# A change to a kernel

A Trainium2 kernel in raw Bass. Each change is traced through the code before it is run; then its result is given, and at the end why.

## The inputs

From the reference program:

~~~python
D_MODEL = 2048
BATCH = 1
SEQ = 256
DEPTH = 2
N_MIXERS = 2
POOL_WINDOWS = (2, 4, 8, 16)
N_POOL_GROUPS = 4
POOL_GROUP_DIM = D_MODEL // N_POOL_GROUPS
ATTN_PATTERNS = ((128, 1), (512, 4), (2048, 16))
N_ATTN_GROUPS = 3
HEAD_DIM = 128
N_SLOTS = 8
GROUP_WIDTH = N_SLOTS * HEAD_DIM
QKV_WIDTH = 3 * N_ATTN_GROUPS * GROUP_WIDTH
BLOCK = 128
N_TOTAL_HEADS = N_ATTN_GROUPS * N_SLOTS
D_FF = 4 * D_MODEL
LN_EPS = 1e-5
DEEPNORM_ALPHA = (2 * DEPTH) ** 0.25
DEEPNORM_BETA = (8 * DEPTH) ** -0.25
N_POOL_LAYERS = (DEPTH + 1) // 2
N_ATTN_LAYERS = DEPTH // 2
DEPTH_2 = 1
MIX_WIDTH = D_MODEL
SSM_WIDTH = MIX_WIDTH // 2
SSM_GROUP = 16
SSM_GROUPS = SSM_WIDTH // SSM_GROUP
SSM_STATE = 64
DT_MIN = 1e-3
DT_MAX = 1e-1
QK_NOPE_DIM = 128
QK_ROPE_DIM = 64
V_HEAD_DIM = 128
MLA_WIDTH = MIX_WIDTH - SSM_WIDTH
MLA_HEADS = MLA_WIDTH // V_HEAD_DIM
Q_LORA_RANK = D_MODEL // 4
KV_LORA_RANK = D_MODEL // 8
ROPE_THETA = 10000.0
Q_BLOCK = 128
CONV_WIDTH = 3
RMS_EPS = 1e-6
def setup_inputs(seed=0):
    out = dict(first_inputs(seed))
    for name, value in second_inputs(seed + 1).items():
        if name != "x":
            out[name + "_2"] = value
    return out
def setup_inputs(seed=0):
    import zlib
    import numpy as np
    out = dict(_drawn_inputs(seed))
    spreads = {}
    factors = {'attn_norm_w_2': 3.322,
     'ssm_lambda_re_2': 200.0,
     'ssm_lambda_im_2': 32.088,
     'ssm_log_dt_2': 35.856,
     'ssm_b_re_2': 44.576,
     'ssm_b_im_2': 45.088,
     'ssm_c_re_2': 44.448,
     'ssm_c_im_2': 44.68,
     'ssm_b_glu_2': 3.357}
    for name, (base, spread) in spreads.items():
        noise = np.random.default_rng([zlib.crc32(name.encode()), seed]).standard_normal(out[name].shape)
        drawn = base * np.exp(spread * noise) if base else spread * noise
        out[name] = __import__('jax').numpy.asarray(drawn.astype(out[name].dtype))
    for name, factor in factors.items():
        out[name] = (out[name] * factor).astype(out[name].dtype)
    return out
~~~

## The kernel

This version passes the check below. Parts that the changes do not touch are left out, as marked.

~~~python
from contextlib import ExitStack
import concourse.bass as bass
from concourse import mybir
F32 = mybir.dt.float32
F32R = mybir.dt.float32r
I32 = mybir.dt.int32
ALU = mybir.AluOpType
ACT = mybir.ActivationFunctionType
AX = mybir.AxisListType
P = 128
T = 256
D = 2048
DT = D // P
# ... lines 14 to 17 left out
CW = 2048
# ... lines 19 to 28 left out
PAD = 16
# ... lines 30 to 33 left out
SCAN_DVE = 12
# ... lines 35 to 66 left out
CONSTS = (("ident", P), ("causal", 384), ("slope", 24), ("twin", P),
          ("count", 4 * PAD), ("freq", 1), ("turns", 1), ("quarter", 1), ("right", 1), ("sign", 1), ("ln_eps", 1), ("rms_eps", 1), ("gated_eps", 1))
# ... lines 69 to 90 left out
X_PARTS = ((0, 2), (2, 4), (4, 8), (8, 12), (12, 16))
# ... lines 92 to 94 left out
WITH_X = {0: 0, 2: 1, 4: 2, 6: 3, 8: 4}
# ... lines 96 to 112 left out
class Steps:
    def __init__(self, eng, sem):
        self.eng, self.sem, self.n, self.it, self.per = eng, sem, 0, None, 0
# ... lines 116 to 118 left out
    def settle(self):
        if self.it is None:
            self.eng.wait_ge(self.sem, self.n)
        else:
            self.eng.wait_ge(self.sem, self.it * self.per + self.n)
    def enter(self, it, per):
        self.it, self.per, self.start = it, per, self.n
    def leave(self, times):
        assert self.n - self.start == self.per, (self.n - self.start, self.per)
        self.it = None
        self.n = self.start + self.per * times
def build(nc, x_t, x_rows, gain_rows, weights, ssm_compact, ssm_skip, features, consts, dist_table, ssm_lam, positions, out):
    with ExitStack() as ctx:
        def sem(name):
            return ctx.enter_context(nc.semaphore(name))
# ... lines 134 to 170 left out
        x_in = at("x_in", 32, [P, DT, T])
# ... lines 172 to 184 left out
        u_pad = at("u_pad", 48, [P, 4, 4, PAD + T])
        pool_turns = at("pool_turns", 88, [P, 2, 512])
        win_a = at("win_a", 65, [P, 4, PAD + T])
        win_b = at("win_b", 69.25, [P, 4, PAD + T])
# ... lines 189 to 244 left out
        mla_hi = at("mla_hi", 73, [P, 8, T], F32R)
        mla_lo = at("mla_lo", 81, [P, 8, T], F32R)
        ps = ctx.enter_context(nc.psum_tensor("ps", [P, 8, 512], F32))
        drive_dram = nc.dram_tensor("drive_tables", (PAIRS, P, 2 * P), F32, kind="Internal").ap()
        read_dram = nc.dram_tensor("read_tables", (PAIRS, P, 3 * P), F32, kind="Internal").ap()
        def half(bank, h):
            return ps[:, bank, h * T:(h + 1) * T]
        def block_ps(b):
            return ps[:, 2 * b:2 * b + 2, :].rearrange("p b (h t) -> p (b h) t", t=T)
        def wait_used(eng, q, s=SLOTS - 1):
            eng.wait_ge(chunk_used, q * SLOTS + (SLOTS + s + 1))
        def up_quad(q0, g, per):
            return q0 if isinstance(g, int) and g == 0 else g * per + (q0 - 1)
        def m_buf(slot, a, b):
            return m_io[:, slot % 2, a:b, :].rearrange("p a t -> p (a t)")
        def fcol(name, i):
            return feat[:, bass.ds(FEAT[name] + i, 1)]
        def ccol(name, a=0, n=None, rows=P):
            n = dict(CONSTS)[name] - a if n is None else n
            return const[0:rows, CONST[name] + a:CONST[name] + a + n]
        landed = [sem(f"landed{i}") for i in range(SLOTS)]
# ... lines 266 to 272 stand in the diff
        tail_done, tok_var, tok_std, tok_xc, tok_turned, tok_y, x_scaled, row_used = (
            sem(n) for n in ("tail_done", "tok_var", "tok_std", "tok_xc", "tok_turned", "tok_y", "x_scaled", "row_used"))
        rows_landed = {n: sem("rows_landed_" + n) for n in ("mix0", "mlp0", "mix1", "mlp1", "final")}
        rows_biased, rows_squared, first_rstd = sem("rows_biased"), sem("rows_squared"), sem("first_rstd")
        block_free = sem("block_free")
        final_gained, final_rstd, final_scaled = sem("final_gained"), sem("final_rstd"), sem("final_scaled")
        down_free = sem("down_free")
        up_made, up_turned, up_moved = sem("up_made"), sem("up_turned"), sem("up_moved")
        rows_made, rows_staged, rows_turned = sem("rows_made"), sem("rows_staged"), sem("rows_turned")
        hidden_ready, hidden_hi, hidden_lo = sem("hidden_ready"), sem("hidden_hi"), sem("hidden_lo")
        conv_start, conv_done, sig_ready = sem("conv_start"), sem("conv_done"), sem("sig_ready")
        pad_ready, summed, pooled, pooled_hi, pooled_lo = (sem(n) for n in ("pad_ready", "summed", "pooled", "pooled_hi", "pooled_lo"))
        y_hi, y_lo, powers_ready = sem("y_hi"), sem("y_lo"), sem("powers_ready")
        norm_sq, norm_var, norm_std, norm_y, norm_hi, norm_lo = (
            sem(n) for n in ("norm_sq", "norm_var", "norm_std", "norm_y", "norm_hi", "norm_lo"))
        qk_made, qk_turned, qk_moved, v_ready = (sem(n) for n in ("qk_made", "qk_turned", "qk_moved", "v_ready"))
        scores_done, shift_ready, exp_done, prob_ready = sem("scores_done"), sem("shift_ready"), sem("exp_done"), sem("prob_ready")
        turned, turned_copied, head_done, head_hi, head_lo = (sem(n) for n in ("turned", "turned_copied", "head_done", "head_hi", "head_lo"))
        compact_landed, skip_landed, job_ready, job_turned, job_lags, job_copied, lags_copied, inner_ready, reads_stored, drive_stored, inner_stored = (
            sem(n) for n in ("compact_landed", "skip_landed", "job_ready", "job_turned", "job_lags", "job_copied", "lags_copied",
                             "inner_ready", "reads_stored", "drive_stored", "inner_stored"))
# ... lines 294 to 297 left out
            sem(n) for n in ("drive_done", "state_copied", "scan_done", "scan_rest_done", "y_done", "y_ready"))
        x_tail_free, mla_sq, mla_var, mla_root = sem("x_tail_free"), sem("mla_sq"), sem("mla_var"), sem("mla_root")
        ssm_sq, ssm_var, ssm_root, ssm_high, ssm_low, y_other = (sem(n) for n in ("ssm_sq", "ssm_var", "ssm_root", "ssm_high", "ssm_low", "y_other"))
        gelu_ready, gelu_hi_ready, gelu_lo_ready, glu_sig, gated = (
            sem(n) for n in ("gelu_ready", "gelu_hi_ready", "gelu_lo_ready", "glu_sig", "gated"))
        v_made, v_copied = sem("v_made"), sem("v_copied")
        m_q, m_q_copied, m_kv_copied, k_wave_ready, rope_done, rope_ready, m_score, m_shift, m_exp, m_prob, m_turned, m_pt, m_out, m_out_copied = (
            sem(n) for n in ("m_q", "m_q_copied", "m_kv_copied", "k_wave_ready", "rope_done", "rope_ready", "m_score", "m_shift", "m_exp", "m_prob",
                             "m_turned", "m_pt", "m_out", "m_out_copied"))
        act_steps, dve_steps, pool_steps = sem("act_steps"), sem("dve_steps"), sem("pool_steps")
        source = {"q": [(block_free, 2 + BLOCK["proj"] + 3)], "kv": [(block_free, 2 + BLOCK["proj"] + 4)]}
        def norm_tmp(name):
            return {"q": q_tmp, "kv": kv_tmp}[name][:]
        def norm_ps(name):
            return half({"q": 0, "kv": 1}[name], 0)
        def down_ps(nb):
            return ps[:, 4 + 2 * (nb % 2):6 + 2 * (nb % 2), :]
        def fill_bank(kind, nb):
            n = FILL[kind, nb]
            return 0 if n == 5 else 2 if n >= 6 and n % 2 == 0 else 6
        def rows_of(a, nb):
# ... lines 319 to 324 stand in the diff
        def scan_hop(eng, step, tmp, pairs, n, prev, cur, level, m):
            a, b = (tmp[:, i, 0:2 * n * m].rearrange("p (r s b) -> p r s b", r=2, s=n) for i in range(2))
            re = hop[:, level, 0:1, pairs].unsqueeze(3).to_broadcast([P, 2, n, m])
            cross = hop[:, level, 1:3, pairs].unsqueeze(3).to_broadcast([P, 2, n, m])
            step(eng.tensor_tensor(a, prev, re, ALU.mult))
            step(eng.tensor_tensor(b, prev[:, ::-1], cross, ALU.mult))
            step.settle()
            step(eng.tensor_tensor(a, a, b, ALU.add))
            step.settle()
            step(eng.tensor_tensor(cur, cur, a, ALU.add))
            step.settle()
        def scan_steps(eng, step, tmp, first, n, j0, j1):
            pairs = slice(first, first + n)
            sv = scan_view(pairs)
            for j in range(j0, j1):
                scan_hop(eng, step, tmp, pairs, n, sv[:, :, :, j - 1], sv[:, :, :, j], 0, 8)
        def scan_levels(eng, step, tmp, first, n):
            pairs = slice(first, first + n)
            ends = scan_view(pairs)[:, :, :, ROUND - 1]
            for level in range(3):
                d = 1 << level
                scan_hop(eng, step, tmp, pairs, n, ends[:, :, :, 0:8 - d], ends[:, :, :, d:8], 1 + level, 8 - d)
        def scan_carry(eng, step, tmp, first, n):
# ... lines 348 to 350 left out
            for r, (pa, pb, o) in enumerate(((pow_re, pow_im, ALU.subtract), (pow_im, pow_re, ALU.add))):
                tgt = sv[:, r, :, 0:m, 1:8]
                step(eng.tensor_tensor(fa, pa[:, pairs, 0:m].unsqueeze(3).to_broadcast(shape),
                                       sv[:, 0, :, m, 0:m].unsqueeze(2).to_broadcast(shape), ALU.mult))
                step(eng.tensor_tensor(fb, pb[:, pairs, 0:m].unsqueeze(3).to_broadcast(shape),
                                       sv[:, 1, :, m, 0:m].unsqueeze(2).to_broadcast(shape), ALU.mult))
                step.settle()
                step(eng.tensor_tensor(tgt, tgt, fa, ALU.add))
                step.settle()
                step(eng.tensor_tensor(tgt, tgt, fb, o))
                step.settle()
        def scan_shift(eng, step, first, n):
            pairs = slice(first, first + n)
            step(eng.memset(state[:, :, pairs, 0:1], 0.0))
            step(eng.tensor_copy(state[:, :, pairs, 1:8], state[:, :, pairs, 8 * ROUND:8 * ROUND + 7]))
            step.settle()
        def times(eng, step, tmp, re, nim, re0, nim0, f_re, f_im, f_nim):
            for out_, fa, fb in ((re, f_re, f_im), (nim, f_nim, f_re)):
                step(eng.tensor_tensor(out_, re0, fa, ALU.mult))
                step(eng.tensor_tensor(tmp, nim0, fb, ALU.mult))
                step.settle()
                step(eng.tensor_tensor(out_, out_, tmp, ALU.add))
                step.settle()
        def copy_y(op, hf, n, rest, low=None):
            a, k = n // 4, n % 4
            banks, tiles = (slice(4, 6), slice(0, 4)) if hf == 0 else (slice(6, 7), slice(4, 6)) if (rest if low is None else low) else (slice(7, 8), slice(6, 8))
            src = ps[32 * k:32 * k + 32, banks, :].rearrange("p n (c a x) -> p (n c) a x", c=2, a=4)[:, :, a].rearrange(
                "p c (j b) -> p c j b", j=ROUND)
            dst = y_mix[32 * a:32 * a + 32, tiles, :].rearrange("p c (b j k) -> p c k j b", j=ROUND, k=STEP)[:, :, k]
            return op(dst, src, *rest)
        @block.sync
        def _(sp):
            def load(q, s, width=CW):
# ... lines 384 to 400 stand in the diff
                    for s in range(SLOTS):
                        load(q, s, widths[s])
            def load_row(name):
                sp.dma_start(row[name][:], gain_rows[ROWS[name]].partition_broadcast(P)).then_inc(rows_landed[name[:-2]], 16)
            load_quads(1, 2)
            sp.dma_start(const[:], consts).then_inc(const_landed, 16)
            load_quads(2, 3)
            sp.dma_start(feat[:], features).then_inc(feat_landed, 16)
            sp.dma_start(lam[:], ssm_lam).then_inc(lam_landed, 16)
            sp.dma_start(pos_i, positions.partition_broadcast(P)).then_inc(lam_landed, 16)
            sp.dma_start(dist[:].rearrange("p g c -> p (g c)"), dist_table).then_inc(dist_landed, 16)
            sp.dma_start(resid[:], x_rows.rearrange("(a p) c -> p a c", p=P)).then_inc(resid_landed, 16)
            load_quads(3, QUAD["mlp0"] + 2)
            sp.wait_ge(y_lo, 4)
            wait_used(sp, QUAD["pool_group"])
            load_row("mix0_g")
            load_row("mix0_b")
            load_quads(QUAD["mlp0"] + 2, QUAD["attn"] + 2)
            sp.wait_ge(drive_stored, 16 + 16 * JOBS)
            sp.wait_ge(reads_stored, 32 + 32 * JOBS)
            sp.wait_ge(inner_stored, 16 + 16 * JOBS)
            load_row("mlp0_g")
            load_quads(QUAD["attn"] + 2, QUAD["attn"] + 6)
            sp.wait_ge(row_used, 1)
            load_row("mlp0_b")
            load_quads(QUAD["attn"] + 6, QUAD["mlp1"] + 2)
            wait_used(sp, QUAD["attn_out"] + 1)
# ... lines 428 to 432 left out
            def load_drive(b):
                sp.dma_start(drive_tab[:, b % 3], drive_dram[8 * b:8 * b + 8].rearrange("n p c -> p n c")
                             .rearrange("p n (r c) -> p n r c", r=2)).then_inc(drive_landed[b % 3], 16)
            def load_read(hf):
                sp.dma_start(read_tab[:], read_dram[16 * hf:16 * hf + 16].rearrange("n p c -> p n c")
# ... lines 438 to 442 left out
            sp.wait_ge(norm_lo, LO0["attn2"] + 8)
# ... lines 444 to 446 left out
            sp.wait_ge(drive_done, 2)
            load_drive(3)
            load_mixer(10, 15)
            sp.wait_ge(drive_done, 8)
            load_read(0)
            load_mixer(15, 18)
            sp.wait_ge(y_done, 1)
# ... lines 454 to 456 left out
            sp.wait_ge(norm_lo, LO0["ffn2"] + 8)
# ... lines 458 to 460 left out
            for h in range(2):
                c = slice(1024 * h, 1024 * h + 1024)
                sp.wait_ge(tok_y, 2 * h + 2)
                sp.dma_start(ov[:, 0, c], out_rows[:, 0, c]).then_inc(out_landed, 16)
            for nb in (1, 3):
                c = slice(512 * nb, 512 * nb + 512)
                sp.wait_ge(tok_y, 4 + nb // 2 + 1)
                sp.dma_start(ov[:, 1, c], out_rows[:, 1, c]).then_inc(out_landed, 16)
            sp.wait_ge(out_landed, 96)
        @block.scalar
        def _(act):
            step = Steps(act, act_steps)
            def hi1(q, s, width=CW):
                act.wait_ge(landed[s], q * 16 + 16)
                act.wait_ge(chunk_used, q * SLOTS + (s + 1))
                act.activation(whi[:, s, 0:width], raw[:, s, 0:width], ACT.Copy).then_inc(hi_ready, 1)
            def hi4(q, widths=(CW,) * 4):
                for s in range(SLOTS):
                    hi1(q, s, widths[s])
# ... lines 480 to 493 left out
            def norm_high(name, dst_hi):
# ... lines 495 to 498 left out
                for p in range(PIECES[k]):
                    act.wait_ge(norm_y, t0 + p + 1)
                    act.activation(dst_hi[:, p * w:p * w + w, :], y[:, p * w:p * w + w, :], ACT.Copy).then_inc(norm_hi, 1)
# ... lines 502 to 504 left out
            def x_piece(name, y, tt, p):
# ... lines 506 to 510 left out
                for i in range(4):
                    k = 4 * p + i
                    o, turned_x = y[:, p, i, :], ps[:, TURNED_IN[name][tt][p], i * P:i * P + P]
                    if bias is None:
                        ins = act.activation(o, turned_x, ACT.Copy, scale=fcol(gain, g0 + k))
# ... lines 516 to 519 left out
                act.activation(xhi[:, 4 * p:4 * p + 4, tt * P:tt * P + P], y[:, p], ACT.Copy).then_inc(norm_hi, 1)
            def stage(tt):
# ... lines 522 to 525 left out
                act.activation(staged[:, tt, :], ps[:, ROWED_IN["attn2"] + tt, :], ACT.Copy).then_inc(rows_staged, 1)
            def move_up(b, dst, turns, func):
                act.wait_ge(up_turned, b * 2 + 2)
                for i in range(4):
                    for j in range(4):
                        src = turns[32 * i:32 * i + 32].rearrange("p t (k q c) -> p q t k c", q=4, c=32)[:, j]
                        to = dst[32 * j:32 * j + 32].rearrange("p k (t i c) -> p i t k c", t=2, c=32)[:, i]
                        ins = act.activation(to, src, func)
# ... lines 534 to 561 left out
            def table_out(j, last=False):
# ... lines 563 to 572 left out
                for i in range(STEP):
                    rows = slice(32 * i, 32 * i + 32)
                    ins = act.activation(lag_out[rows, :, 32 * i:P], ps[rows, 3, 0:256].rearrange("p (e c) -> p e c", e=2)[:, :, 0:P - 32 * i],
                                         ACT.Copy)
# ... lines 577 to 579 left out
                if last:
                    ins = act.activation(drive_out[:].rearrange("p e r c -> p (e r c)"), ps[:, 2, :], ACT.Copy)
                else:
                    for i in range(4):
                        for k in range(STEP):
                            ins = act.activation(drive_out[32 * k:32 * k + 32, :, :, 32 * i:32 * i + 32].rearrange("p e r c -> p (e r) c"),
                                                 drive_turns[32 * i:32 * i + 32, :, k, :], ACT.Copy)
# ... lines 587 to 592 left out
            def mlp(name, tables=False):
# ... lines 594 to 600 left out
                def split(g, last=False):
# ... lines 602 to 604 left out
                    act.activation(last_hi[:] if last else hid_hi[:], hid[:], ACT.Copy).then_inc(hidden_hi, 1)
                hi4(q0 + 1)
                activate(0)
                split(0)
                with act.Fori(0, n - 2) as g:
                    hi4(g * 2 + (q0 + 2))
                    activate(g + 1)
                    for s in range(SLOTS):
                        if tables and s == 2:
                            table_out(g)
                        hi1(g * 2 + (q0 + 3), s)
                    split(g + 1)
                    if tables:
                        inner_store(g)
                hi4(q0 + 2 * n - 2)
                activate(n - 1)
                split(n - 1, True)
                for s in range(SLOTS):
                    if tables and s == 2:
                        table_out(n - 2)
                    hi1(q0 + 2 * n - 1, s)
                if tables:
                    inner_store(n - 2)
# ... lines 628 to 633 stand in the diff
                act.activation(xhi[:, k0:k1, :], x_in[:, k0:k1, :], ACT.Copy).then_inc(x_hi_ready, 1)
            def part_high(n):
                s, j0, j1 = W_PARTS[n]
                c = slice(512 * j0, 512 * j1)
                act.wait_ge(landed[s] if n in ENDS else piece_landed[INNER[n]], 16)
                act.activation(whi[:, s, c], raw[:, s, c], ACT.Copy).then_inc(hi_ready if n in ENDS else piece_hi, 1)
            for n in range(len(W_PARTS)):
# ... lines 641 to 660 stand in the diff
                    wait_used(act, QUAD["pool_group"], g - 3)
                act.activation(pool_hi[g % 3][:], win_a[:, :, PAD:PAD + T] if (4 - g) % 2 else win_b[:, :, PAD:PAD + T],
                               ACT.Copy).then_inc(pooled_hi, 1)
            def mixed_high(g):
                grp = 3 - g
# ... lines 666 to 684 stand in the diff
            hi1(g0, 0)
            hi1(g0, 1)
            pooled_high(2)
# ... lines 688 to 693 stand in the diff
            mixed_high(0)
            mixed_high(1)
            mixed_high(2)
            mixed_high(3)
            act.wait_ge(lam_landed, 32)
            act.activation(par[:, 0, :], lam[:, 2, :], ACT.Exp).then_inc(trig_ready, 1)
            hi4(QUAD["pool_out"] + 1)
            act.wait_ge(angles_ready, 1)
            act.activation(par[:, 1, :], par[:, 1, :], ACT.Exp).then_inc(trig_ready, 1)
            act.wait_ge(angles_ready, 3)
            act.activation(par[:, 2, :], par[:, 2, :], ACT.Sin)
            act.activation(par[:, 3, :], par[:, 3, :], ACT.Sin).then_inc(trig_ready, 1)
            hi4(QUAD["pool_out"] + 2)
            act.wait_ge(angles_ready, 4)
            act.activation(rope_wave[:], rope_wave[:], ACT.Sin, scale=ccol("sign")).then_inc(trig_ready, 1)
            hi4(QUAD["pool_out"] + 3)
            act.wait_ge(const_landed, 16)
            act.wait_ge(feat_landed, 16)
            tail("mix0", "ln_eps", y_x, QUAD["mlp0"])
            mlp("mlp0", True)
            tail("mlp0", "ln_eps", y_x, QUAD["attn"])
            def copy_v(b):
                n, bank = 4 * VALUES[b] % V_SLOTS, 2 * (b % 2)
                wait_used(act, QUAD["attn"] + b)
                act.activation(v_rows[:, n:n + 4].rearrange("p n t d -> p t n d"), ps[:, bank:bank + 2, :].rearrange("p t (n d) -> p t n d", d=HD),
                               ACT.Copy).then_inc(v_ready, 1)
            def move_qk(b):
# ... lines 721 to 726 left out
                for a in range(4):
                    for j in range(4):
                        part = qk_turns[32 * a:32 * a + 32].rearrange("p t (k q c) -> p q t k c", q=4, c=32)[:, j]
                        to = dst[32 * j:32 * j + 32].rearrange("p k (t i c) -> p i t k c", t=2, c=32)[:, a]
                        ins = act.activation(to, part, ACT.Copy)
                ins.then_inc(qk_moved, 1)
            def copy_turned(h):
                act.wait_ge(turned, h + 1)
                act.activation(prob_t[:], ps[:, 4:7, 0:384], ACT.Copy).then_inc(turned_copied, 1)
            def copy_head(h):
                act.wait_ge(head_done, h + 1)
                act.activation(heads_hi[:, bass.ds(h, 1), :].rearrange("p a t -> p (a t)"), half(7, 0), ACT.Copy).then_inc(head_hi, 1)
# ... lines 739 to 821 left out
            for nb in range(4):
                act.activation(row_block(xn, 0, nb), row_block(resid, 0, nb), ACT.Copy, scale=row_rstd[:, 0:1]).then_inc(tok_xc, 1)
# ... lines 824 to 839 left out
            def copy_u(b):
# ... lines 841 to 844 left out
                for a in range(4):
                    for k in range(STEP):
                        src = block_ps(b)[32 * a:32 * a + 32].rearrange("p c (b j k) -> p c k j b", j=ROUND, k=STEP)[:, :, k]
                        dst = u_step[32 * k:32 * k + 32, 16 * b + a:16 * b + 16:4, :].rearrange("p c (j b) -> p c j b", j=ROUND)
                        ins = act.activation(dst, src, ACT.Copy)
                ins.then_inc(block_free, 1)
            def copy_in(b):
                wait_used(act, *PLACE["proj", 4 * b + 3 if b < 3 else 14])
                n = 4 if b == 2 else 3
                act.activation(mix_in[:, 4 * b - 8:4 * b - 8 + n, :], block_ps(b % 2)[:, 0:n, :], ACT.Copy).then_inc(block_free, 1)
            def copy_state(i):
                act.wait_ge(drive_done, i + 1)
                act.activation(state[:, :, 4 * i:4 * i + 4, ROUND:], ps[:, 4 + i % 4, :].rearrange("p (e r c) -> p r e c", e=4, r=2),
                               ACT.Copy).then_inc(state_copied, 1)
            def y_copies(hf, n0, n1, last, func=ACT.Copy):
# ... lines 860 to 896 left out
            def copy_q(h):
                act.wait_ge(m_q, h + 1)
                act.activation(m_buf(h, 0, 1), half(0, 0), ACT.Copy).then_inc(m_q_copied, 1)
            def copy_kv(h):
                wait_used(act, *PLACE["mla", h])
                act.activation(m_buf(h, 2, 3), half(1, 0), ACT.Copy).then_inc(m_kv_copied, 1)
            def copy_v_all(i):
# ... lines 904 to 907 left out
                act.activation(v_all[i][:], ps[:, V_BANKS[i], :], ACT.Copy).then_inc(v_copied, 1)
# ... lines 909 to 914 left out
            def copy_turned_mla(h):
                act.wait_ge(m_turned, h + 1)
                act.activation(m_turned_buf[:, 0:384], ps[:, 3, 0:384], ACT.Copy).then_inc(m_pt, 1)
            def copy_out(h):
                act.wait_ge(m_out, h + 1)
                act.activation(mla_out[:, h, :], half(4, 0), ACT.Copy).then_inc(m_out_copied, 1)
# ... lines 921 to 923 left out
            def gelu_high(hf):
                act.wait_ge(gelu_ready, hf + 1)
                act.wait_ge(y_ready, hf + 1)
                act.activation(gelu_hi[:, 4 * hf:4 * hf + 4, :], y_mix[:, 4 * hf:4 * hf + 4, :], ACT.Copy).then_inc(gelu_hi_ready, 1)
# ... lines 928 to 933 left out
            def gated_high(i):
                act.wait_ge(gated, i + 1)
                for k in range(2 * i, 2 * i + 2):
                    ins = act.activation(ssm_hi[:, k, :], y_mix[:, k, :], ACT.Copy, scale=fcol("ssm_out_norm_w_2", k))
                ins.then_inc(ssm_high, 1)
            def mla_high(h):
# ... lines 940 to 942 left out
                act.activation(mla_hi[:, h, :], mla_out[:, h, :], ACT.Copy, scale=fcol("mla_out_norm_w_2", h)).then_inc(norm_hi, 1)
# ... lines 944 to 1010 left out
            def conv_first(g, half_):
                if not (isinstance(g, int) and g == 0):
                    act.wait_ge(conv_done, g * 2 + (half_ - 1))
                move_up(g * 2 + (UP["ffn"] + half_), up_sum[:, half_], pair_turns[half_], ACT.Copy)
# ... lines 1015 to 1024 left out
            def ffn_split(g, last=False):
# ... lines 1026 to 1028 left out
                act.activation(end_hi[:] if last else hid_hi[:], hid[:], ACT.Copy).then_inc(hidden_hi, 1)
# ... lines 1030 to 1044 left out
            hi4(q0 + 1)
            group(0, q0 + 2)
            with act.Fori(0, n - 2) as g:
                group(g + 1, g * 3 + (q0 + 4))
                hi4(g * 3 + (q0 + 6))
# ... lines 1050 to 1054 left out
            for nb in (0, 2):
                o = row_block(out_rows, 1, nb)
                act.activation(o, o, ACT.Copy, scale=row_rstd[:, 1:2]).then_inc(final_scaled, 1)
# ... lines 1058 to 1062 left out
        def _(dve):
            step = Steps(dve, dve_steps)
            def lo1(q, s, width=CW):
                dve.wait_ge(hi_ready, q * SLOTS + (s + 1))
                dve.tensor_tensor(wlo[:, s, 0:width], raw[:, s, 0:width], whi[:, s, 0:width].bitcast(F32),
                                  ALU.subtract).then_inc(lo_ready, 1)
# ... lines 1069 to 1261 left out
            dve.memset(win_a[:, :, 0:PAD], 0.0)
            dve.memset(win_b[:, :, 0:PAD], 0.0)
            dve.memset(u_pad[:, :, :, 0:PAD].rearrange("p a n t -> p (a n) t"), 0.0).then_inc(pad_ready, 1)
            def op(out_, a, b_, o):
                step(dve.tensor_tensor(out_, a, b_, o))
                step.settle()
# ... lines 1268 to 1282 left out
                ts(out_, out_, right, None, ALU.add)
                ts(out_, out_, 3.1415925, -3.1415925, ALU.min, ALU.max)
            def x_low_first(n):
                k0, k1 = X_PARTS[n]
                dve.wait_ge(x_hi_ready, n + 1)
                dve.tensor_tensor(xlo[:, k0:k1, :], x_in[:, k0:k1, :], xhi[:, k0:k1, :].bitcast(F32), ALU.subtract).then_inc(x_lo_ready, 1)
            def part_low(n):
                s, j0, j1 = W_PARTS[n]
                c = slice(512 * j0, 512 * j1)
                if n in ENDS:
                    dve.wait_ge(hi_ready, s + 1)
                else:
                    dve.wait_ge(piece_hi, INNER[n] + 1)
                dve.tensor_tensor(wlo[:, s, c], raw[:, s, c], whi[:, s, c].bitcast(F32),
                                  ALU.subtract).then_inc(lo_ready if n in ENDS else piece_lo, 1)
            def turn_u(b):
                if b:
                    dve.wait_ge(block_free, 2 + b)
                for tt in range(2):
                    if tt == 0:
                        dve.wait_ge(pool_made, b + 1)
# ... lines 1304 to 1317 stand in the diff
            n_re, den, a_im = (par[:, i, :] for i in (4, 5, 6))
            tmp = par[:, 0, :]
            def first_angles():
                dve.wait_ge(trig_ready, 1)
                op(par[:, 1, :], lr, dt, ALU.mult)
                dve.sem_inc(angles_ready, 1)
                op(par[:, 4, :], li, dt, ALU.mult)
                reduce_angle(par[:, 2, :], par[:, 4, :], par[:, 5, :], 1.0 / TWO_PI, 0.0, 0.0)
                dve.sem_inc(angles_ready, 1)
                reduce_angle(par[:, 3, :], par[:, 4, :], par[:, 5, :], 1.0 / TWO_PI, 0.25, TWO_PI / 4)
                dve.sem_inc(angles_ready, 1)
            def parameters():
                dve.wait_ge(trig_ready, 3)
                op(a_re, par[:, 1, :], par[:, 3, :], ALU.mult)
                op(a_im, par[:, 1, :], par[:, 2, :], ALU.mult)
                step(dve.tensor_scalar(n_re, a_re, 1.0, None, ALU.subtract))
                step.settle()
                op(den, lr, lr, ALU.mult)
                op(tmp, li, li, ALU.mult)
                op(den, den, tmp, ALU.add)
                op(z_re, n_re, lr, ALU.mult)
# ... lines 1339 to 1362 left out
            def pooled_mean(g):
                dve.wait_ge(summed, g + 1)
                res = (win_a if (4 - g) % 2 else win_b)[:, :, PAD:PAD + T]
                dve.scalar_tensor_tensor(out=res, in0=res, scalar=1.0 / POOL_WINDOWS[3 - g], in1=u_pad[:, g, :, PAD:PAD + T],
                                         op0=ALU.mult, op1=ALU.subtract).then_inc(pooled, 1)
            def pooled_low(g):
                dve.wait_ge(pooled_hi, g + 1)
                res = win_a if (4 - g) % 2 else win_b
                dve.tensor_tensor(pool_lo[g % 3][:], res[:, :, PAD:PAD + T], pool_hi[g % 3][:].bitcast(F32),
                                  ALU.subtract).then_inc(pooled_lo, 1)
            def mixed_out(g):
                grp = 3 - g
                b = BLOCK["pool_group"] + g
                wait_used(dve, QUAD["pool_group"], g)
                for nt in range(4):
                    ins = dve.tensor_scalar(u_pad[:, g, nt, PAD:PAD + T], block_ps(b % 2)[:, nt, :],
                                            fcol("pool_scale", 4 * grp + nt), None, ALU.mult)
                ins.then_inc(block_free, 1)
            def mixed_low(g):
                grp = 3 - g
                dve.wait_ge(y_hi, g + 1)
                dve.tensor_tensor(xlo[:, 4 * grp:4 * grp + 4, :], u_pad[:, g, :, PAD:PAD + T],
                                  xhi[:, 4 * grp:4 * grp + 4, :].bitcast(F32), ALU.subtract).then_inc(y_lo, 1)
                lo1(QUAD["pool_out"], g)
            g0 = QUAD["pool_group"]
# ... lines 1388 to 1413 stand in the diff
            mixed_low(1)
            mixed_out(2)
            mixed_low(2)
            mixed_out(3)
            mixed_low(3)
            dve.wait_ge(resid_ready, 2)
            q, u = QUAD["pool_out"], UNITS["pool_out"]
            b_glu = feat[:, FEAT["ssm_b_glu_2"]:FEAT["ssm_b_glu_2"] + 8]
            step(dve.tensor_scalar(b_glu, b_glu, 0.5, None, ALU.mult))
            first_angles()
            for nb in range(3):
                lo4(q + nb + 1)
                if nb == 0:
                    rope_angles()
                    reduce_angle(rope_wave[:], rope_angle, rope_tmp, ccol("turns"), ccol("quarter"), ccol("right"))
                    dve.sem_inc(angles_ready, 1)
                elif nb == 1:
                    parameters()
                    step(dve.memset(c_pow[:, 0, 0, :], 1.0))
                    step(dve.memset(c_pow[:, 2, 0, :], 0.0))
# ... lines 1434 to 1612 left out
            def wave_k():
                dve.wait_ge(trig_ready, 4)
                dve.wait_ge(block_free, 2 + BLOCK["proj"] + 4)
# ... lines 1616 to 1846 left out
                add_half(1, nb, 4 + nb, down_free, base + 4 + nb + 1)
                if nb == 0:
                    finish_first()
                else:
                    gain_last(nb - 1)
            close_stats(1, True)
            gain_last(3)
            dve.wait_ge(final_gained, 4)
            dve.wait_ge(tok_std, TOKEN["final", 1] + 1)
            dve.reciprocal(row_rstd[:, 1:2], row_std[:, 1:2]).then_inc(final_rstd, 1)
            dve.wait_ge(final_rstd, 1)
            for nb in (1, 3):
                o = row_block(out_rows, 1, nb)
                dve.tensor_scalar(o, o, row_rstd[:, 1:2], None, ALU.mult).then_inc(tok_y, 1)
        @block.gpsimd
        def _(pool):
            step = Steps(pool, pool_steps)
            pool.wait_ge(pad_ready, 1)
            pool.wait_ge(const_landed, 16)
            for g in range(4):
# ... lines 1867 to 1872 stand in the diff
                    pool.wait_ge(pooled_lo, min(g, 2))
                n = 0
                while shift < w:
                    dst = bufs[n % 2]
                    step(pool.tensor_tensor(dst[:, :, PAD:PAD + T], src[:, :, PAD:PAD + T],
                                            src[:, :, PAD - shift:PAD - shift + T], ALU.add))
                    step.settle()
                    src, shift, n = dst, shift * 2, n + 1
                assert (src is win_a) == ((4 - g) % 2 == 1)
                head = src[:, :, PAD:2 * PAD]
                pool.tensor_tensor(head, head, ccol("count", PAD * grp, PAD).unsqueeze(1).to_broadcast([P, 4, PAD]),
                                   ALU.mult).then_inc(summed, 1)
            wait_used(pool, QUAD["pool_group"], 2)
            for t in (b_wide, c_wide, b_four):
                step(pool.memset(t[:].rearrange("p e r k c -> p (e r k c)"), 0.0))
            step(pool.memset(lag_out[:].rearrange("p e c -> p (e c)"), 0.0))
            pool.sem_inc(inner_stored, 16)
            pool.sem_inc(drive_stored, 16)
            pool.sem_inc(reads_stored, 32)
            pool.sem_inc(job_copied, 1)
# ... lines 1893 to 1896 left out
            with pool.Fori(0, JOBS) as j:
# ... lines 1898 to 1901 left out
                for e in range(2):
                    tile = bass.ds(j * 2 + e, 1)
                    def product(first, table, n, both, wide):
# ... lines 1905 to 1912 left out
                        for g in range(2):
                            rows = slice(64 * g, 64 * g + 64)
                            step(pool.tensor_tensor(wide[rows, e, :, :, 16 * g:16 * g + 16], a[rows], b[rows], ALU.add))
                            if not both:
                                same = [64, 2, STEP, 16]
                                step(pool.tensor_tensor(b_four[rows, e, :, :, 16 * g:16 * g + 16], a[rows, :, STEP - 1:STEP, :].to_broadcast(same),
                                                        b[rows, :, STEP - 1:STEP, :].to_broadcast(same), ALU.add))
# ... lines 1920 to 1949 left out
            rest = 16 - SCAN_DVE
            for hf in range(2):
                first = 16 * hf + SCAN_DVE
                pool.wait_ge(state_copied, 4 * hf + 4)
                scan_steps(pool, step, rest_tmp, first, rest, 1, ROUND)
                scan_levels(pool, step, rest_tmp, first, rest)
                for s0 in range(0, rest, 2):
                    scan_carry(pool, step, rest_tmp, first + s0, 2)
                scan_shift(pool, step, first, rest)
# ... lines 1959 to 1980 left out
        def _(pe):
            pe.sem_inc(chunk_used, SLOTS)
            pe.sem_inc(block_free, 2)
# ... lines 1984 to 2157 left out
            def mlp(name, other, tables=False):
                q0, h0, n, u0 = QUAD[name], HIDDEN[name], FF // HID, UP[name]
                def rest(g):
# ... lines 2161 to 2176 left out
                with pe.Fori(0, n - 2) as g:
                    rest(g)
                    up_rows(g * 2 + (q0 + 3), 0, g * 2 + (2 * u0 + 4))
                rest(n - 2)
# ... lines 2181 to 2184 left out
            for n, (s, j0, j1) in enumerate(W_PARTS):
                pieces = [(tt, j) for tt in range(2) for j in range(j0, j1)]
                if n in WITH_X:
                    pe.wait_ge(x_hi_ready, WITH_X[n] + 1)
                if n in ENDS:
                    pe.wait_ge(hi_ready, s + 1)
                else:
                    pe.wait_ge(piece_hi, INNER[n] + 1)
                for tt, j in pieces:
                    pe.matmul(ps[:, tt, :], xhi[:, 4 * s + j, tt * P:tt * P + P], whi[:, s, 512 * j:512 * j + 512], start=s + j == 0, stop=False)
                if n in WITH_X:
                    pe.wait_ge(x_lo_ready, WITH_X[n] + 1)
# ... lines 2197 to 2200 left out
                else:
                    pe.wait_ge(piece_lo, INNER[n] + 1)
                for tt, j in pieces:
                    ins = pe.matmul(ps[:, tt, :], xhi[:, 4 * s + j, tt * P:tt * P + P], wlo[:, s, 512 * j:512 * j + 512], start=False, stop=s + j == 6)
                    if tt == 0 and s + j == 6:
                        ins.then_inc(pool_made, 1)
                if n in ENDS:
                    ins.then_inc(chunk_used, 1)
            for b in range(1, 4):
                if b >= 2:
                    pe.wait_ge(pool_turned, 2 * b - 2)
                for s in range(SLOTS):
                    chunk(b, s)
                    for tt in range(2):
                        ins = rows_tile(ps[:, 2 * (b % 2) + tt, :], s, tt, range(4 * s, 4 * s + 4), xhi, xlo, s == 0, s == 3)
                        if tt == 0 and s == 3:
                            ins.then_inc(pool_made, 1)
                    ins.then_inc(chunk_used, 1)
            for g in range(4):
                b = BLOCK["pool_group"] + g
                pe.wait_ge(pooled_lo, g + 1)
                if g < 2:
                    pe.wait_ge(pool_turned, 2 * g + 6)
                else:
                    pe.wait_ge(block_free, b + 1)
# ... lines 2226 to 2245 left out
            pe.wait_ge(block_free, 2 + BLOCK["proj"])
# ... lines 2247 to 2381 left out
            def drive(b):
                pe.wait_ge(block_free, 2 + n0 + b // 2 + 1)
# ... lines 2384 to 2408 left out
            def proj_tile(i):
                if i % 4 == 0:
                    pe.wait_ge(block_free, n0 + i // 4 + 1)
# ... lines 2412 to 2501 left out
            def out_rows_tile(kind, i, tt):
                hi, lo = (ssm_hi, ssm_lo) if kind == "out_ssm" else (mla_hi, mla_lo)
                k0 = 4 * (i % 2)
                return rows_tile(ps[:, fill_bank(kind, i // 2) + tt, :], PLACE[kind, i][1], tt, range(k0, k0 + 4), hi, lo, i % 2 == 0, i % 2 == 1)
# ... lines 2506 to 2591 left out
            pe.wait_ge(block_free, b0 + 1)
# ... lines 2593 to 2599 left out
def shape_constants():
# ... lines 2601 to 2618 left out
    put("count", np.broadcast_to(np.concatenate([w / np.minimum(np.arange(1, PAD + 1), w) for w in POOL_WINDOWS]), (P, 4 * PAD)))
# ... lines 2620 to 2630 left out
def pack_weights(i):
# ... lines 2632 to 2635 left out
    def rows(w):
        return w.reshape(-1, 4, P, w.shape[1] // 512, 512).transpose(0, 3, 2, 1, 4).reshape(-1, P, CW)
    def mlp(up, down):
        u, d = blocks(up).reshape(-1, 4, P, CW), rows(down).reshape(-1, 4, P, CW)
# ... lines 2640 to 2643 left out
    def ffn(up, down):
        u, d = blocks(up).reshape(2, -1, 4, P, CW), rows(down).reshape(-1, 4, P, CW)
# ... lines 2646 to 2653 left out
    parts = [blocks(i["pool_w_in"][0]).reshape(4, 4, P, CW)[::-1].reshape(-1, P, CW),
             np.concatenate([rows(i["pool_w_group"][0, 3 - g]) for g in range(4)]),
# ... lines 2656 to 2673 left out
    chunks = {"proj": np.concatenate([rows(w[:, 0:512]), columns(w[:, 512:1792]), columns(np.concatenate([w[:, 1792:1856], w[:, 1824:1856], w[:, 1792:1824]], axis=1))]), "mla": mla,
# ... lines 2675 to 2678 left out
def pack_ssm(i):
    import numpy as np
    compact, skip = np.zeros((P, PAIRS, 4, 16), np.float32), np.zeros((PAIRS, STEP, 32, STEP, 32), np.float32)
    for n, part in enumerate(("re", "im")):
        b, c = i[f"ssm_b_{part}_2"][0].reshape(PAIRS, P, 16), i[f"ssm_c_{part}_2"][0].transpose(0, 2, 1).reshape(PAIRS, P, 16)
# ... lines 2684 to 2690 left out
def kernel(**inputs):
# ... lines 2692 to 2699 left out
    arrays = {
        "x_t": i["x"][0].T.reshape(4, 4, P, T).transpose(0, 2, 1, 3).reshape(4, P, 4 * T),
# ... lines 2702 to 2720 left out
~~~

## The check

Each version is built for the chip and then run in the instruction-level simulator with its race detector on. The run must end, and the outputs must be finite and agree with the reference within bounds. A version can fail by a data race, a semaphore race, a deadlock, NaN or inf, wrong values, a read of memory that it has not written, or a refusal by the build. The simulator fills memory that was never written with NaN and refuses most reads of bytes that still belong to an earlier tile.

## Change 1, to the kernel above

~~~diff
--- before.py
+++ after.py
@@ -266,7 +266,8 @@
         hi_ready, lo_ready, chunk_used = sem("hi_ready"), sem("lo_ready"), sem("chunk_used")
         x_landed = [sem(f"x_landed{i}") for i in range(len(X_PARTS))]
         piece_landed = [sem(f"piece_landed{i}") for i in range(6)]
-        piece_hi, piece_lo, pool_made, pool_turned = sem("piece_hi"), sem("piece_lo"), sem("pool_made"), sem("pool_turned")
+        piece_hi, piece_lo, pool_made, pool_turned, half_placed = (
+            sem(n) for n in ("piece_hi", "piece_lo", "pool_made", "pool_turned", "half_placed"))
         const_landed, feat_landed, dist_landed, lam_landed, out_landed = sem("const_landed"), sem("feat_landed"), sem("dist_landed"), sem("lam_landed"), sem("out_landed")
         ones_ready = sem("ones_ready")
         x_hi_ready, x_lo_ready, resid_landed, resid_ready = sem("x_hi_ready"), sem("x_lo_ready"), sem("resid_landed"), sem("resid_ready")
@@ -319,6 +320,18 @@
             return a[:, :, 512 * nb:512 * nb + 512]
         def row_block(a, tt, nb):
             return a[:, tt, 512 * nb:512 * nb + 512]
+        def load_x(eng, n):
+            k0, k1 = X_PARTS[n]
+            a, b = (k % 4 * T for k in (k0, k1 - 1))
+            eng.dma_start(x_in[:, k0:k1, :], x_t[k0 // 4, :, a:b + T].rearrange("p (n t) -> p n t", t=T)).then_inc(x_landed[n], 16)
+        def place_squares(op, b, rows, rest):
+            u = u_pad[:, b, :, PAD:PAD + T]
+            for i in rows:
+                for j in range(4):
+                    part = pool_turns[32 * i:32 * i + 32].rearrange("p t (k q c) -> p q t k c", q=4, c=32)[:, j]
+                    to = u[32 * j:32 * j + 32].rearrange("p k (t i c) -> p i t k c", t=2, c=32)[:, i]
+                    ins = op(to, part, *rest)
+            return ins
         block = ctx.enter_context(nc.Block())
         def scan_view(pairs):
             return state[:, :, pairs, ROUND:].rearrange("p r s (j b) -> p r s j b", b=8)
@@ -384,17 +397,11 @@
                 sp.wait_ge(lo_ready, q * SLOTS + (s + 1))
                 sp.dma_start(raw[:, s, 0:width],
                              weights[bass.ds(q * SLOTS + s, 1), :, 0:width].rearrange("a p c -> p (a c)")).then_inc(landed[s], 16)
-            def load_x(n):
-                k0, k1 = X_PARTS[n]
-                a, b = (k % 4 * T for k in (k0, k1 - 1))
-                sp.dma_start(x_in[:, k0:k1, :], x_t[k0 // 4, :, a:b + T].rearrange("p (n t) -> p n t", t=T)).then_inc(x_landed[n], 16)
             def load_part(n):
                 s, j0, j1 = W_PARTS[n]
                 c = slice(512 * j0, 512 * j1)
                 sp.dma_start(raw[:, s, c], weights[s, :, c]).then_inc(landed[s] if n in ENDS else piece_landed[INNER[n]], 16)
             for n in range(len(W_PARTS)):
-                if n in WITH_X:
-                    load_x(WITH_X[n])
                 load_part(n)
             def load_quads(q0, q1, widths=(CW,) * 4):
                 with sp.Fori(q0, q1) as q:
@@ -628,6 +635,8 @@
                     row_sqrt(name, 0, "ln_eps")
                     table_out(JOBS - 1, True)
                     inner_store(n - 1)
+            for n in range(len(X_PARTS)):
+                load_x(act, n)
             def x_high(n):
                 k0, k1 = X_PARTS[n]
                 act.wait_ge(x_landed[n], 16)
@@ -641,20 +650,13 @@
                 if n in WITH_X:
                     x_high(WITH_X[n])
                 part_high(n)
-            hi4(1)
             def scale_resid(tt):
                 act.wait_ge(resid_landed, 16)
                 act.mul(resid[:, tt, :], resid[:, tt, :], ALPHA).then_inc(resid_ready, 1)
             act.wait_ge(pad_ready, 1)
             def place_u(b):
                 act.wait_ge(pool_turned, 2 * b + 2)
-                u = u_pad[:, b, :, PAD:PAD + T]
-                for i in range(4):
-                    for j in range(4):
-                        part = pool_turns[32 * i:32 * i + 32].rearrange("p t (k q c) -> p q t k c", q=4, c=32)[:, j]
-                        to = u[32 * j:32 * j + 32].rearrange("p k (t i c) -> p i t k c", t=2, c=32)[:, i]
-                        ins = act.activation(to, part, ACT.Copy)
-                ins.then_inc(block_free, 1)
+                place_squares(act.activation, b, range(2) if b == 3 else range(4), (ACT.Copy,)).then_inc(half_placed if b == 3 else block_free, 1)
             def pooled_high(g):
                 act.wait_ge(pooled, g + 1)
                 if g >= 3:
@@ -666,19 +668,21 @@
                 act.wait_ge(block_free, 2 + BLOCK["pool_group"] + g + 1)
                 act.activation(xhi[:, 4 * grp:4 * grp + 4, :], u_pad[:, g, :, PAD:PAD + T], ACT.Copy).then_inc(y_hi, 1)
                 hi1(QUAD["pool_out"], g)
+            for s in range(3):
+                hi1(1, s)
             place_u(0)
-            hi1(2, 0)
-            hi1(2, 1)
+            hi1(1, 3)
+            for s in range(3):
+                hi1(2, s)
             pooled_high(0)
-            hi1(2, 2)
             hi1(2, 3)
             place_u(1)
-            for tt in range(2):
-                scale_resid(tt)
+            scale_resid(0)
             hi1(3, 0)
             hi1(3, 1)
+            scale_resid(1)
+            hi1(3, 2)
             pooled_high(1)
-            hi1(3, 2)
             hi1(3, 3)
             place_u(2)
             g0 = QUAD["pool_group"]
@@ -688,6 +692,7 @@
             hi1(g0, 2)
             place_u(3)
             hi1(g0, 3)
+            act.wait_ge(half_placed, 1)
             act.wait_ge(block_free, 6)
             load_compact(0)
             pooled_high(3)
@@ -1304,14 +1309,18 @@
                     else:
                         wait_used(dve, b)
                     dve.transpose(pool_turns[:, tt, :], ps[:, 2 * (b % 2) + tt, :]).then_inc(pool_turned, 1)
+                if b == 3:
+                    dve.wait_ge(pool_turned, 8)
+                    place_squares(dve.tensor_copy, b, range(2, 4), ()).then_inc(block_free, 1)
             for n in range(len(W_PARTS)):
                 if n in WITH_X:
                     x_low_first(WITH_X[n])
                 part_low(n)
             lr, li, dt = lam[:, 0, :], lam[:, 1, :], par[:, 0, :]
-            for s in range(3):
-                lo1(1, s)
+            lo1(1, 0)
+            lo1(1, 1)
             turn_u(0)
+            lo1(1, 2)
             lo1(1, 3)
             lo1(2, 0)
             a_re, na_im, z_re, nz_im, z_im = c_pow[:, 0, 1, :], c_pow[:, 2, 1, :], *(z_pow[:, i, STEP - 1, :] for i in range(3))
@@ -1388,26 +1397,26 @@
             lo1(2, 1)
             pooled_mean(0)
             lo1(2, 2)
+            turn_u(1)
             pooled_low(0)
-            turn_u(1)
             lo1(2, 3)
             lo1(3, 0)
             lo1(3, 1)
             pooled_mean(1)
             lo1(3, 2)
+            turn_u(2)
             pooled_low(1)
-            turn_u(2)
             lo1(3, 3)
             lo1(g0, 0)
             lo1(g0, 1)
             pooled_mean(2)
+            pooled_low(2)
             lo1(g0, 2)
-            pooled_low(2)
             turn_u(3)
+            dve.wait_ge(feat_landed, 16)
+            mixed_out(0)
+            pooled_mean(3)
             lo1(g0, 3)
-            dve.wait_ge(feat_landed, 16)
-            pooled_mean(3)
-            mixed_out(0)
             pooled_low(3)
             mixed_low(0)
             mixed_out(1)
@@ -1867,6 +1876,8 @@
                 grp = 3 - g
                 w = POOL_WINDOWS[grp]
                 pool.wait_ge(block_free, 2 + g + 1)
+                if g == 3:
+                    pool.wait_ge(half_placed, 1)
                 src, shift = u_pad[:, g], 1
                 bufs = (win_a, win_b)
                 if g >= 1:
~~~

### Trace

1. Diff by hunk.
   - Semaphores: `half_placed` joins a five-name tuple.
   - `load_x(eng, n)` moves to build scope. `place_squares(op, b, rows, rest)` is new: it reads `pool_turns` and writes `u_pad[:, b]`.
   - SP loses its `load_x` calls, and ACT gains five at the head of its stream.
   - ACT: `hi4(1)` is split and moved below `wait_ge(pad_ready, 1)`. `place_u(3)` does only i=0,1 and increments `half_placed`. The order of `hi1`, `scale_resid` and `pooled_high` changes. A `half_placed` wait precedes `load_compact(0)`.
   - DVE: `turn_u(3)` copies i=2,3 and increments `block_free`. `lo1`, `turn_u`, `pooled_low` and `mixed_out(0)` move.
   - Pool: at g=3 it also waits for `half_placed`.

2. New names and the moved load. Five names meet five strings. `place_squares` uses `pool_turns` and `u_pad`, both allocated earlier. ACT's stream opens with definitions, then `load_x(act, n)` for n=0..4. Each DMA increments its own `x_landed[n]` by 16, and `x_high(n)` waits for 16 on that one. For n=1: k0,k1=2,4, a=512, b=768, so columns 512:1024 make 2 tiles of 256, matching `x_in[:, 2:4, :]`. The Trainium skill's DMA page has plain copies issued from SP or ACT alike. No SP wait went away with the calls.

3. Is the DVE copy legal? For i=2, j=1, `part` is partitions 64:96 with shape [32,2,4,32], and `to` is partitions 32:64 with the same shape. There is one SBUF input, and no earlier VectorE instruction has two that start in different quadrants, so the two-input quadrant hazard does not arise. `dve.transpose` on `pool_turns` immediately precedes it, and the same-engine read-after-write needs a wait: `dve.wait_ge(pool_turned, 8)` counts both transposes of blocks 0..3.

4. Do ACT and DVE collide in `u_pad[:, 3]`? Columns are t*128 + i*32 + c. ACT takes i=0,1 (0..63 and 128..191), DVE i=2,3 (64..127 and 192..255). These are disjoint; both only read `pool_turns`.

5. `block_free` values. PE gives 2; `place_u(0..2)` give 3, 4, 5; DVE's turn gives 6; `mixed_out(0)` gives 7. Could DVE's increment overtake ACT's third? `turn_u(3)` starts with `dve.wait_ge(block_free, 2 + b)` = 5, so no. `mixed_out(0)` now precedes `pooled_mean(3)`, whose `summed` wait used to order it after 6. Now 6 comes from DVE itself, earlier in its strict FIFO, so 7 follows 6. Each threshold is met by only one set of increments.

6. Who takes 6 or more to mean that all of block 3 is placed? Pool g=3 has `pool.wait_ge(half_placed, 1)` beside `block_free` 6. ACT has both waits before `load_compact(0)`. `pooled_mean(3)` waits `summed` 4, behind both. PE g=2 waits for `b + 1` = 7, meaning block 4 evacuated from banks 0,1, which `mixed_out(0)` supplies. `mixed_high(0)` waits for 7 and reads `u_pad[:, 0]`, written by `mixed_out(0)`. None relies on ACT's half without a wait.

7. `pool_turns` reuse: `turn_u(3)` overwrites it after `block_free` 5, when `place_u(2)` has read it. Most later occupants of 88..92 KiB are left out; Pool and ACT hold both waits before moving on, and DVE's `pooled_mean(3)` inherits them.

8. Deadlock, first trip (q=1). DVE: `lo1(1,0)`, `lo1(1,1)`, `turn_u(0)`. ACT first waits `pad_ready`, which DVE's memsets raise before its W_PARTS loop. `hi1(1,0..2)` need `chunk_used` 5..7, from the parts of quad 0. `turn_u(0)` needs `pool_made` 1 and `chunk_used` 8, again quad 0 only. `place_u(0)` needs `pool_turned` 2. `lo1(1,2)` and `lo1(1,3)` then find their highs. No cycle.

9. Middle trip. ACT's `hi1(2,0..2)` need `chunk_used` 9..11, from PE chunks (1,0..2), whose lows are issued by then. DVE does `lo1(2,0)`, `lo1(2,1)`, `pooled_mean(0)`; `lo1(2,2)` is served because `hi1(2,2)` now stands before `pooled_high(0)`. `turn_u(1)` needs `block_free` 3, `pool_made` 2 and `chunk_used` 12, reached after `lo1(1,3)`. `pooled_low(0)` needs `pooled_hi` 1, which follows `pooled` 1.
   For q=3, `lo1(3,2)` stands before `turn_u(2)` and `pooled_low(1)`, and `hi1(3,2)` stands before `pooled_high(1)`. `pooled_mean(1)` needs `summed` 2, so Pool needs `block_free` 4 and `pooled_lo` 1, both earlier. `scale_resid` waits only for `resid_landed`, queued on SP after the quad-2 loads; those are freed by the lows of quad 1.

10. Last trip. `turn_u(2)` needs `chunk_used` 16, met after `lo1(2,3)`. Then `lo1(3,3)`, `lo1(g0,0..1)` and `pooled_mean(2)`: Pool at g=2 needs `block_free` 5 and `pooled_lo` 2, both earlier. `pooled_low(2)` immediately follows its mean, yet waits `pooled_hi` 3, which ACT gives after `pooled` 3, so data order holds. ACT issues `pooled_high(2)` before `hi1(g0,2)`, matching DVE. `turn_u(3)` needs `chunk_used` 20, reached after `lo1(3,3)`.
    `mixed_out(0)` waits for quad `pool_group` slot 0. PE's group 0 needs `pooled_lo` 1, `pool_turned` 6 and the weights of slot 0; none lies behind `mixed_out(0)`. `pooled_mean(3)` then needs Pool, which needs `half_placed` from `place_u(3)`; that needs `pool_turned` 8, already given. `lo1(g0,3)` needs `hi1(g0,3)`, issued before ACT's new wait. No cycle.

11. Counter order. `hi_ready` and `lo_ready` count in chunk order, so a swap would mis-serve consumers. ACT issues (1,0)..(1,3), (2,0)..(2,3), (3,0)..(3,3), (g0,0)..; DVE the same, with (g0,3) still last. The sequence is monotone.

12. Buffers under the new order. Pool g=3 (w=2) writes only `win_a`, whose g=1 result was consumed by `pooled_lo` 2. `win_b`, holding g=2, is untouched. `mixed_out(0)` overwrites `u_pad[:, 0]`, read by Pool (`summed` 1) and by `pooled_mean(0)`, both earlier. `pool_lo[0]` is rewritten by `pooled_low(3)` after `mixed_out(0)` saw slot 0 used. Banks: `mixed_out(0)` reads 0,1 while group 1 writes 2,3 after `pool_turned` 8; group 2 returns to 0,1 only at `block_free` 7.

13. Weighing. No fault appears in the printed lines. The riskiest new access is Pool's read of `u_pad[:, 3]`, written by two engines; `pool.wait_ge(half_placed, 1)` together with `block_free` 6 closes it. What remains open is left-out code that might take `block_free` 6 as block 3 fully placed. The forecast is that the version will pass.

Verdict before the run: it passes the check (chance of passing: 88 in 100).

### Result

The version passed the check. It also gave the right result on a Trainium2 chip.

## Why change 1 passed

A near version failed with a semaphore race:

~~~text
SemaphoreRace: DVE (I-3171) increments semaphore 149:block_free from 6 to 7 and is not ordered after Activation (I-755)'s wait for it >= 6, which can be met by Activation (I-749) (incremented it to 6) and also by this update: on hardware the wait may pass after either.
~~~

From that version to this one:

~~~diff
--- before.py
+++ after.py
@@ -657,5 +657,5 @@
             def place_u(b):
                 act.wait_ge(pool_turned, 2 * b + 2)
-                place_squares(act.activation, b, range(2) if b == 3 else range(4), (ACT.Copy,)).then_inc(block_free, 1)
+                place_squares(act.activation, b, range(2) if b == 3 else range(4), (ACT.Copy,)).then_inc(half_placed if b == 3 else block_free, 1)
             def pooled_high(g):
                 act.wait_ge(pooled, g + 1)
@@ -1312,5 +1312,5 @@
                 if b == 3:
                     dve.wait_ge(pool_turned, 8)
-                    place_squares(dve.tensor_copy, b, range(2, 4), ()).then_inc(half_placed, 1)
+                    place_squares(dve.tensor_copy, b, range(2, 4), ()).then_inc(block_free, 1)
             for n in range(len(W_PARTS)):
                 if n in WITH_X:
~~~

The weak point is `block_free` around 6 and 7. `mixed_out(0)` now stands before `pooled_mean(3)`, so DVE raises the count for block 4 without first waiting on `summed`, which had placed it behind 6. Two lines keep the count ordered. DVE's `place_squares(dve.tensor_copy, b, range(2, 4), ()).then_inc(block_free, 1)` gives 6, and the later `mixed_out(0)` gives 7 from the same engine. The Trainium skill's PSUM page calls VectorE's queue strict FIFO. ACT's half has its own semaphore through `half_placed if b == 3 else block_free`, and Pool and ACT wait for both.

The near version swaps the two: ACT's half raises `block_free` and DVE's half raises `half_placed`. Nothing DVE waits for before `mixed_out(0)` then covers ACT's increment, since `wait_used(dve, QUAD["pool_group"], g)` follows PE, and nothing PE has waited for by then lies behind `place_u(3)`. The message names this: I-3171 on DVE raises 6 to 7, unordered after I-755's wait for 6, likely `act.wait_ge(block_free, 6)`, which I-749 on ACT also meets. Pool could then pass its wait for 6 on DVE's increment while ACT's half is unplaced (not run on a chip). The deciding rule, that an increment which a wait did not count, but which could meet it in place of one it counted, must be ordered after that wait or after the increments it counted, is the one behind the message.

The trace in hindsight. The forecast was right. Step 5 decided it: with 6 and 7 both from DVE, "7 follows 6", and `dve.wait_ge(block_free, 2 + b)` at 5 keeps DVE behind ACT's third placement. Step 9 gives one false reason: "served because `hi1(2,2)` now stands before `pooled_high(0)`". `pooled_high(0)` waits only for `pooled` 1, which DVE's `pooled_mean(0)` gives before `lo1(2,2)`, so either order is served; the absence of a cycle stands. Recounting the thresholds 5, 6, 7, `chunk_used` 8 to 20 and the column ranges agrees. Step 13 ranks Pool's read of `u_pad[:, 3]` above the count itself. Its doubt about left-out code taking 6 as block 3 fully placed is settled by the passing runs, as is step 7's about later occupants.

To carry over. When one step's work is split between two engines and a later increment is moved earlier, check which engine raises each value of the shared counter: the counted half is safe on the engine that raises the next value (both on compute instructions), or on another if that raise is ordered after the counted half's increment or after every wait for it; the counted half's own increment must likewise be ordered after the earlier counts or after every wait for them, here by `dve.wait_ge(block_free, 2 + b)`; and every reader of the whole must be ordered after the other half too, here by a semaphore of its own, waited on directly or through another engine's signal.
